# A change to a kernel

A Trainium2 kernel in raw Bass. Each change is traced through the code before it is run; then its result is given, and at the end why.

## The inputs

From the reference program:

~~~python
D_MODEL = 1024
BATCH = 1
SEQ = 1024
DEPTH = 1
CHUNK = 64
Q_BLOCK = 128
EPS = 1e-6
DA_HEADS = 4
DA_HEAD_DIM = 64
DA_V_DIM = 2 * DA_HEAD_DIM
DA_QK = DA_HEADS * 2 * DA_HEAD_DIM
DA_WIDTH = DA_HEADS * DA_V_DIM
GDN_HEADS = 4
GDN_K_DIM = 128
GDN_V_DIM = 128
GDN_QK = GDN_HEADS * GDN_K_DIM
GDN_WIDTH = GDN_HEADS * GDN_V_DIM
CONV_WIDTH = 4
N_BRANCHES = 2
D_IN = 2 * DA_QK + 2 * DA_WIDTH + 2 * GDN_QK + 2 * GDN_WIDTH + 2 * GDN_HEADS + N_BRANCHES * D_MODEL
kernel_name = "hybrid_diffattn_gdn_gated_merge"
_drawn_inputs = setup_inputs
def setup_inputs(seed: int = 0) -> dict:
    key = jax.random.key(seed)
    ks = jax.random.split(key, 16)
    f32 = jnp.float32
    x = jax.random.normal(ks[0], (BATCH, SEQ, D_MODEL), f32)
    norm_w = 1.0 + 0.02 * jax.random.normal(ks[1], (DEPTH, D_MODEL), f32)
    w_in = jax.random.normal(ks[2], (DEPTH, D_MODEL, D_IN), f32) * D_MODEL ** -0.5
    da_q_gain = 1.0 + 0.02 * jax.random.normal(ks[3], (DEPTH, DA_HEAD_DIM), f32)
    da_k_gain = 1.0 + 0.02 * jax.random.normal(ks[4], (DEPTH, DA_HEAD_DIM), f32)
    da_lambda = 0.1 * jax.random.normal(ks[5], (DEPTH, 4, DA_HEAD_DIM), f32)
    da_out_gain = 1.0 + 0.02 * jax.random.normal(ks[6], (DEPTH, DA_V_DIM), f32)
    gdn_conv_w = jax.random.normal(ks[7], (DEPTH, CONV_WIDTH, 2 * GDN_QK + GDN_WIDTH), f32) * CONV_WIDTH ** -0.5
    gdn_a_log = jnp.log(jax.random.uniform(ks[8], (DEPTH, GDN_HEADS), f32, 1.0, 16.0))
    dt = jnp.exp(jax.random.uniform(ks[9], (DEPTH, GDN_HEADS), f32, math.log(1e-3), math.log(1e-1)))
    gdn_dt_bias = dt + jnp.log(-jnp.expm1(-dt))
    gdn_norm_w = 1.0 + 0.02 * jax.random.normal(ks[10], (DEPTH, GDN_V_DIM), f32)
    w_up_da = jax.random.normal(ks[11], (DEPTH, DA_WIDTH, D_MODEL), f32) * DA_WIDTH ** -0.5
    w_up_gdn = jax.random.normal(ks[12], (DEPTH, GDN_WIDTH, D_MODEL), f32) * GDN_WIDTH ** -0.5
    w_out = jax.random.normal(ks[13], (DEPTH, D_MODEL, D_MODEL), f32) * D_MODEL ** -0.5
    return {"x": x, "norm_w": norm_w, "w_in": w_in, "da_q_gain": da_q_gain,
            "da_k_gain": da_k_gain, "da_lambda": da_lambda, "da_out_gain": da_out_gain,
            "gdn_conv_w": gdn_conv_w, "gdn_a_log": gdn_a_log, "gdn_dt_bias": gdn_dt_bias,
            "gdn_norm_w": gdn_norm_w, "w_up_da": w_up_da, "w_up_gdn": w_up_gdn, "w_out": w_out}
def setup_inputs(seed=0):
    import zlib
    import numpy as np
    out = dict(_drawn_inputs(seed))
    spreads = {}
    factors = {'norm_w': 3.653,
     'da_q_gain': 8.0,
     'da_k_gain': 8.0,
     'da_lambda': 3.821,
     'da_out_gain': 8.0,
     'gdn_norm_w': 8.0}
    for name, (base, spread) in spreads.items():
        noise = np.random.default_rng([zlib.crc32(name.encode()), seed]).standard_normal(out[name].shape)
        drawn = base * np.exp(spread * noise) if base else spread * noise
        out[name] = __import__('jax').numpy.asarray(drawn.astype(out[name].dtype))
    for name, factor in factors.items():
        out[name] = (out[name] * factor).astype(out[name].dtype)
    return out
~~~

## The kernel

This version passes the check below. Parts that the changes do not touch are left out, as marked.

~~~python
import math
from contextlib import ExitStack
import concourse.bass as bass
from concourse import mybir
F32 = mybir.dt.float32
F32R = mybir.dt.float32r
ALU = mybir.AluOpType
ACT = mybir.ActivationFunctionType
AX = mybir.AxisListType
P = 128
SEQ, DM = 1024, 1024
NT = SEQ // P
NK = DM // P
HALF = 512
CHUNK = 64
HEADS = 4
HD = 128
SUB = 64
# ... lines 19 to 28 left out
LEVELS = 3
NEG = -1.0e30
class Signal:
    def __init__(self, sem, per=1, lead=0):
        self.sem, self.per, self.lead = sem, per, lead
    def at(self, step, k=None):
        return step * self.per + (self.lead + (self.per if k is None else k))
def hybrid_block(nc, x, norm_w, w_in, da_q_gain, da_k_gain, da_lambda, da_out_gain, conv_w,
                 gdn_a_log, gdn_dt_bias, gdn_norm_w, w_up_da, w_up_gdn, w_out, out):
    ctx = ExitStack()
    with ctx:
        def sig(name, per=1, lead=0):
            return Signal(ctx.enter_context(nc.semaphore(name)), per, lead)
        def sb(scope, name, shape, dt=F32):
            return scope.enter_context(nc.sbuf_tensor(name, shape, dt))
# ... lines 44 to 54 left out
        ident = sb(ctx, "ident", [P, P])
        tri = sb(ctx, "tri", [P, P])
        all_ones = sb(ctx, "all_ones", [P, P])
        vec_rows = sb(ctx, "vec_rows", [64, P])
        vec = sb(ctx, "vec", [P, 64])
        half_conv = sb(ctx, "half_conv", [P, 12, TAPS])
        gain_b = sb(ctx, "gain_b", [P, 1])
        gain_a = sb(ctx, "gain_a", [P, 1])
        gain_qk = sb(ctx, "gain_qk", [P, 1])
        neg_lam = sb(ctx, "neg_lam", [P, 1])
        mask_lhs = sb(ctx, "mask_lhs", [P, P])
        neg_rows = sb(ctx, "neg_rows", [P, CHUNK])
        ones1 = sb(ctx, "ones1", [P, 1])
        token_scalars = sb(ctx, "token_scalars", [P, 8, NT, HEADS])
        a_dt = sb(ctx, "a_dt", [P, 2, HEADS])
        neg_half = sb(ctx, "neg_half", [P, 64])
        lam_rows = sb(ctx, "lam_rows", [P, 4, SUB])
        lam_junk = sb(ctx, "lam_junk", [P, SUB])
        lam_s = sb(ctx, "lam_s", [P, 4])
# ... lines 74 to 84 stand in the diff
        S = sb(scope_ab, "S", [P, HEADS, P])
        masks = sb(scope_ab, "masks", [P, 2, P])
        mask_neg = sb(scope_ab, "mask_neg", [P, P])
        unit = sb(scope_ab, "unit", [P, BLK])
        neg_unit = sb(scope_ab, "neg_unit", [P, 1])
        block_of = sb(scope_ab, "block_of", [P, N_BLK])
        even_odd = sb(scope_ab, "even_odd", [P, 2])
        scope = ExitStack()
        pre = sb(scope, "pre", [P, TAPS - 1 + SEQ])
        acc = sb(scope, "acc", [P, SEQ])
        th = sb(scope, "th", [P, SEQ])
        cw = sb(scope, "cw", [P, TAPS])
        ab_rows = sb(scope, "ab_rows", [8, SEQ])
        ab = sb(scope, "ab", [P, NT, 8])
        qk_st = sb(scope, "qk_st", [P, 2, 8, P])
# ... lines 100 to 105 left out
        scope = ExitStack()
# ... lines 107 to 110 left out
        at = sb(scope, "at", [P, 2, HEADS, P])
# ... lines 112 to 136 left out
        scope = ExitStack()
# ... lines 138 to 144 left out
        k_tok = sb(scope, "k_tok", [P, NT, 2, SUB])
# ... lines 146 to 159 left out
        scope = ExitStack()
# ... lines 161 to 165 left out
        scope = ExitStack()
        x_res = sb(scope, "x_res", [P, NT, DM])
        out_sb = sb(scope, "out_sb", [P, NT, DM])
        scope.close()
        m32 = zv[:, 0:8, :]
        vec_loaded = sig("vec_loaded")
        lam_loaded = sig("lam_loaded")
        ab_loaded = sig("ab_loaded")
        x_loaded = [sig(f"x_loaded{b}", 16) for b in range(NT)]
        consts_ready = sig("consts_ready")
        vec_T = sig("vec_T")
        vec_ready = sig("vec_ready")
        lam_sums = sig("lam_sums")
        lam_exp = sig("lam_exp")
        lam_ready = sig("lam_ready")
        row_sq_dve = sig("row_sq_dve")
# ... lines 182 to 188 stand in the diff
        w_loaded = [sig(f"w_loaded{b}", 16) for b in range(2)]
        w_hi_ready = sig("w_hi_ready")
        w_lo_ready = sig("w_lo_ready", lead=2)
        w_used = sig("w_used", lead=2)
        proj_half0 = sig("proj_half0")
        proj_out = sig("proj_out", 2, lead=2)
        conv_w_ready = sig("conv_w_ready")
        conv_acc = sig("conv_acc", TAPS, lead=TAPS)
        conv_th = sig("conv_th", lead=1)
        conv_done = sig("conv_done", lead=1)
        z_th_ready = sig("z_th_ready")
        z_silu = sig("z_silu", lead=1)
        ab_T = sig("ab_T")
        a2_dve = sig("a2_dve")
        a2_act = sig("a2_act")
# ... lines 204 to 289 left out
        m_hi_ready = sig("m_hi_ready")
        m_lo_ready = sig("m_lo_ready")
        x_res_loaded = sig("x_res_loaded", 16 * NT)
        out_mm = sig("out_mm", NT - 1)
        out_sum = sig("out_sum", NT, lead=NT)
        stored = sig("stored", 16)
        G_AB, G_ZB, G_FILL = 12, 13, 17
        G_QK = G_FILL + 2 * NT - 1
        G_C = G_QK + 2
        LAST_TILES = 3
        G_END = G_C + 4 * (HEADS - 1) + LAST_TILES
        PAIR_D = G_END
        PAIR_E = PAIR_D + NK
        passed = sig("passed")
        def settle(eng):
# ... lines 305 to 311 stand in the diff
        B_AT = {"state": 0, "products": 5, "v_new": 8, "update": 14, "X": 52, "Y4": 57, "X4": 62, "V4": 66, "out": 66,
                "Y5": 70, "X5": 75, "V5": 79, "Y6": 83, "V6": 87}
        def b_place(t, what):
            if t < 0:
                return 0 if what == "products" else B_AT[what] + B_FIRST - B_STEPS
            if t == NT - 1 and what == "out":
                return B_FIRST + t * B_STEPS + B_AT["X"]
            return B_FIRST + t * B_STEPS + B_AT[what]
        def b_events():
            events = []
            for g in range(B_TILES):
                events += [(48 * g + 24, "split", g, 0), (48 * g + 36, "take", g, 0),
                           (48 * g + 48, "take", g, 1), (48 * g + 48, "split", g, 1)]
            return events
        C_START, C_TILE = (24, 16, 8), (6, 5, 4, 3)
# ... lines 327 to 350 left out
        VEC_ROWS = [(0, conv_w[0].rearrange("w (c p) -> (w c) p", p=P)), (48, norm_w[0].rearrange("(k p) -> k p", p=P)),
                    (56, gdn_norm_w), (57, da_out_gain), (58, da_q_gain), (59, da_k_gain)]
# ... lines 353 to 361 left out
        def h_bank(n):
            return n if n < NK else (2 + n - NK if n < NK + 6 else n - NK - 4)
# ... lines 364 to 372 left out
        g_dram_rows = g_dram.ap().rearrange("t h n -> (t h) n")
        gate_b_flat = gate_b[:, :, :].rearrange("p n s -> p (n s)")
        block = ctx.enter_context(nc.Block())
        @block.sync
        def _(sp):
            def load_slab(pair, b, src):
                sp.wait_ge(w_lo_ready.sem, w_lo_ready.at(pair * 2 + (b - 2)))
                settle(sp)
                dst = w_raw[:, b, :]
                if len(src.shape) == 3:
                    dst = dst.rearrange("p (k n) -> p k n", k=src.shape[1])
                sp.dma_start(dst, src).then_inc(w_loaded[b].sem, 16)
            def load_tile(pair, col):
                for b in range(2):
                    load_slab(pair, b, w_in_k[:, 4 * b:4 * b + 4, bass.ds(col, P)])
# ... lines 388 to 398 stand in the diff
            sp.dma_start(a_dt[:, 1, :], gdn_dt_bias.broadcast_to([P, HEADS])).then_inc(ab_loaded.sem, 16)
            with sp.Fori(1, 12) as j:
                load_tile(j, j * P + COL_QB)
            load_tile(G_AB, COL_AB)
            with sp.Fori(0, HEADS) as j:
                load_tile(j + G_ZB, j * P + (COL_QB + 3 * WIDTH))
            def store_gate(t):
                sp.wait_ge(proj_out.sem, proj_out.at(t * 2 + (G_FILL + 1)))
                settle(sp)
                sp.dma_start(gate_dram_flat[bass.ds(t * P, P), :], gate_st[:, :]).then_inc(gate_stored.sem, 16)
            load_tile(G_FILL, COL_VA)
            load_tile(G_FILL + 1, COL_GATE)
            with sp.Fori(1, NT - 1) as t:
                load_tile(t * 2 + G_FILL, t * P + COL_VA)
                store_gate(t - 1)
# ... lines 414 to 418 left out
            with sp.Fori(1, HEADS) as h:
                load_tile(h * 4 + (G_C - 4), h * P + COL_QA)
                load_tile(h * 4 + (G_C - 3), h * P + COL_KA)
                for i in range(2):
                    load_tile(h * 4 + (G_C - 2 + i), h * P + (COL_GATE + DM + (HEADS * i - 1) * P))
            for i in range(2):
                load_tile(G_C + 4 * (HEADS - 1) + i, COL_GATE + DM + (HEADS * i + HEADS - 1) * P)
# ... lines 426 to 429 left out
            def load_gate(j, b):
                sp.wait_ge(gate_stored.sem, gate_stored.at(NT - 2))
                sp.wait_ge(c_y.sem, c_y.at(HEADS * NT - 1))
                sp.wait_ge(d_gated.sem, d_gated.at(j * 2 + (b - 2)))
                settle(sp)
                sp.dma_start(gate_a[:, b, :], gate_dram_flat[bass.ds((j * 2 + b) * P, P), :]).then_inc(gate_loaded[b].sem, 16)
            with sp.Fori(0, NK // 2 - 1) as j:
# ... lines 437 to 442 left out
            for c in range(2):
                for k in range(NK):
                    load_slab(PAIR_E + c * NK // 2 + k // 2, k % 2, w_out_k[:, k, c * HALF:(c + 1) * HALF])
                    for t in {7: [NT - 2, NT - 1]}.get(k, [k - 1] if k else []) if c == 0 else []:
                        sp.wait_ge(w_used.sem, w_used.at(PAIR_E * 2 - 1))
                        sp.wait_ge(d_gated.sem, d_gated.at(NK - 1))
                        sp.dma_start(x_res[:, t, :], x_t[:, t, :]).then_inc(x_res_loaded.sem, 16)
                    if c == 1:
                        sp.wait_ge(out_sum.sem, out_sum.at(0, k + 1))
                        sp.dma_start(out_t[:, k, 0:HALF], out_sb[:, k, 0:HALF]).then_inc(stored.sem, 16)
            for t in range(NT):
                sp.wait_ge(out_sum.sem, out_sum.at(1, t + 1))
                sp.dma_start(out_t[:, t, HALF:DM], out_sb[:, t, HALF:DM]).then_inc(stored.sem, 16)
            sp.wait_ge(stored.sem, stored.at(2 * NT - 1))
        @block.gpsimd
        def _(pool):
            made = [0]
            def link(ins):
                made[0] += 1
                ins.then_inc(consts_ready.sem, 1)
                pool.wait_ge(consts_ready.sem, made[0])
            pool.sem_inc(w_lo_ready.sem, w_lo_ready.lead)
            pool.sem_inc(qk_pow.sem, qk_pow.lead)
            link(pool.memset(ident[:, :], 0.0))
            link(pool.affine_select(out=ident[:, :], in_=ident[:, :], compare_op=ALU.not_equal, fill=1.0,
# ... lines 468 to 478 left out
            assert made[0] == N_CONSTS
# ... lines 480 to 483 left out
            def row_pow(t):
                pool.wait_ge(row_ms_ready.sem, row_ms_ready.at(t))
                pool.tensor_tensor(row_r[:, t:t + 1], row_ms[:, t:t + 1], neg_half[:, 0:1], ALU.pow)\
                    .then_inc(row_r_ready.sem, 1)
# ... lines 488 to 563 left out
                                       neg_half[:, 0:2 * NT], ALU.pow).then_inc(c_r.sem, 1)
                stream("start", 0)
                stream("start", 1)
                for t in range(NT):
                    stream("scores", t)
                    pool.wait_ge(c_oms.sem, c_oms.at(h * NT + t))
                    pool.tensor_tensor(at_s[:, 4:5], at_s[:, 3:4], neg_half[:, 0:1], ALU.pow).then_inc(c_opow.sem, 1)
                    stream("output", t)
            with pool.Fori(0, HEADS - 1) as h:
                head(h, False)
            head(HEADS - 1, True)
            with pool.Fori(0, NK) as p:
                for b in range(2):
                    split_lo(p + (PAIR_D + 1), b)
            with pool.Fori(0, NK - 1) as p:
                for b in range(2):
# ... lines 580 to 589 stand in the diff
            act.sem_inc(c_pT_sb.sem, c_pT_sb.lead)
            act.sem_inc(c_vtok.sem, c_vtok.lead)
            act.sem_inc(st_sq.sem, st_sq.lead)
            def split_hi(pair, b):
                act.wait_ge(w_loaded[b].sem, w_loaded[b].at(pair))
                act.wait_ge(w_used.sem, w_used.at(pair * 2 + (b - 2)))
# ... lines 596 to 632 stand in the diff
            act.activation(lam_s[:, 2:4], lam_s[:, 0:2], ACT.Exp).then_inc(lam_exp.sem, 1)
            def take_bank(dst, g, pair, half, func=ACT.Copy, scale=1.0):
                if half == 0:
                    act.wait_ge(proj_half0.sem, proj_half0.at(g))
                else:
                    act.wait_ge(w_used.sem, w_used.at(pair * 2 + 1))
                n = dst.shape[0]
                settle(act)
                act.activation(dst, PS[0:n, half, :], func, scale=scale).then_inc(proj_out.sem, 1)
            def conv_tile(g):
                split_hi(g + 1, 0)
                act.wait_ge(conv_acc.sem, conv_acc.at(g - 1))
                for half in range(2):
                    at = TAPS - 1 + half * HALF
                    take_bank(pre[:, at:at + HALF], g, g, half)
# ... lines 648 to 660 left out
            act.activation(log1p[:, 2, :, :], log1p[:, 1, :, :], ACT.Exp, scale=-1.0).then_inc(a2_act.sem, 1)
            act.activation(log1p[:, 7, :, :], ab[:, :, HEADS:2 * HEADS], ACT.Exp, scale=-1.0).then_inc(a2_act.sem, 1)
            def z_tile(j):
                split_hi(j + (G_ZB + 1), 0)
                for half in range(2):
# ... lines 666 to 668 left out
                    act.activation(sq8[:, half, :, :].rearrange("p c d -> p (c d)"), banks(2 + 2 * half), ACT.Square)\
# ... lines 670 to 676 left out
                act.activation(th[:, :], zv_flat[:, bass.ds(j * SEQ, SEQ)], ACT.Tanh, scale=0.5).then_inc(z_th_ready.sem, 1)
# ... lines 678 to 712 left out
            def decay_row(t):
# ... lines 714 to 720 left out
                act.activation(egl[:, t % 2, :], qd[:, :, P - 1], ACT.Copy).then_inc(eg_ready.sem, 1)
                if t + 1 < NT:
                    load_grow(t + 1)
            def take_X(t):
                act.wait_ge(x0_T.sem, x0_T.at(t))
                act.activation(X[:, :, :], bank4(2), ACT.Copy).then_inc(x0_ready.sem, 1)
            def take_Y(t, n):
                act.wait_ge(y_mm.sem, y_mm.at(t, n))
                rows = slice(CHUNK, P) if n == LEVELS else slice(0, P)
                act.activation(Y[rows, :], PS[rows, 3, 0:HEADS * CHUNK], ACT.Copy).then_inc(y_ready.sem, 1)
            def take_V(t, n):
                act.wait_ge(v_mm.sem, v_mm.at(t, n))
                level = 3 + n
                act.activation(halves(V[:, :, :], level, 1), halves(bank4(5), level, 1), ACT.Copy).then_inc(v_ready.sem, 1)
            def take_corner(t):
                act.wait_ge(v_mm.sem, v_mm.at(t, LEVELS))
                act.activation(V[0:CHUNK, :, CHUNK:P], PS[0:CHUNK, 4, 0:HEADS * CHUNK].rearrange("p (h n) -> p h n", h=HEADS),
                               ACT.Copy, scale=-1.0).then_inc(v_ready.sem, 1)
            def scaled_k(t):
# ... lines 740 to 742 left out
                for h in range(HEADS):
                    act.activation(k_tail[:, t % 2, h, :], bank4(2)[:, h, :], ACT.Copy, scale=token_scalars[:, 4, t, h:h + 1])\
                        .then_inc(kv_scaled.sem, 1)
            def scaled_v(t):
# ... lines 747 to 751 left out
                for h in range(HEADS):
                    act.activation(v_in[:, h, :], bank4(3)[:, h, :], ACT.Copy, scale=token_scalars[:, 2, t, h:h + 1])\
                        .then_inc(kv_scaled.sem, 1)
            def take_v_new(t):
# ... lines 756 to 758 left out
                act.activation(v_new[:, :, :], bank4(7), ACT.Copy).then_inc(vnew_ready.sem, 1)
            def out_squares(t):
                act.wait_ge(o_mm.sem, o_mm.at(t))
                for h in range(HEADS):
                    if h == 0 and t > 0:
                        act.wait_ge(on_T.sem, on_T.at(t - 1))
                    act.activation(on_b[:, h, :], bank4(6)[:, h, :], ACT.Square, accum_out=o_ss[:, h:h + 1])\
# ... lines 766 to 804 left out
            def head(h, last):
# ... lines 806 to 820 left out
                for s in (1, 0):
                    act.wait_ge(c_kT1.sem, c_kT1.at(h, 2 - s))
                    act.activation(qk_sq[:, s, :], banks(4 - 2 * s), ACT.Square).then_inc(c_sq.sem, 1)
                act.wait_ge(c_z.sem, h + 1)
                settle(act)
                act.activation(z_th[:, :], zv_flat[:, bass.ds(h * SEQ + 8 * SEQ, SEQ)], ACT.Tanh, scale=0.5)\
# ... lines 827 to 830 left out
                act.activation(v_tok[:, :, :].rearrange("p t d -> p (t d)"), banks(6), ACT.Copy).then_inc(c_vtok.sem, 1)
                act.wait_ge(c_kT2.sem, c_kT2.at(h))
                act.activation(k_hi[:, :], banks(2), ACT.Copy, scale=gain_qk[:, 0:1]).then_inc(c_kT.sem, 1)
                def exps(t):
# ... lines 835 to 838 left out
                    for m in range(2):
                        act.activation(prob[:, m, 0:n], banks(2 + 2 * m)[:, 0:n], ACT.Exp, bias=nm[:, m:m + 1],
                                       scale=r_qk[:, 0, t, m:m + 1], accum_out=l_sum[:, m:m + 1]).then_inc(c_p.sem, 1)
                exps(0)
                stream("start", 1)
                for t in range(NT):
# ... lines 845 to 848 left out
                    act.activation(probT[:, 0:t + 1, :].rearrange("p t d -> p (t d)"), banks(6)[:, 0:n], ACT.Copy)\
# ... lines 850 to 854 left out
                    act.activation(o_junk[:, :], PS[:, 6, 0:P], ACT.Square, accum_out=at_s[:, 0:1]).then_inc(c_oss.sem, 1)
# ... lines 856 to 861 left out
            for i, half, k in Y_ORDER:
                toks = slice(half * HALF, (half + 1) * HALF)
                act.activation(y_hi[:, 4 * i + k, toks], zv[:, (8, 0)[i] + k, toks], ACT.Copy).then_inc(yhi_ready.sem, 1)
            def round_m(n):
                act.wait_ge(d_gated.sem, d_gated.at(n))
                settle(act)
                act.activation(h_hi_flat[:, bass.ds(n * SEQ, SEQ)], zv_flat[:, bass.ds(n * SEQ, SEQ)], ACT.Copy, scale=0.5)\
                    .then_inc(m_hi_ready.sem, 1)
            split_hi(PAIR_D + 1, 0)
            split_hi(PAIR_D + 1, 1)
            with act.Fori(1, NK) as n:
                split_hi(n + (PAIR_D + 1), 0)
                round_m(n - 1)
                split_hi(n + (PAIR_D + 1), 1)
            act.wait_ge(d_gated.sem, d_gated.at(NK - 1))
            act.activation(h_hi[:, NK - 1, :], m32[:, NK - 1, :], ACT.Copy, scale=0.5).then_inc(m_hi_ready.sem, 1)
            with act.Fori(0, NK - 1) as p:
                for b in range(2):
                    split_hi(p + (PAIR_E + 1), b)
        @block.tensor
        def _(pe):
            pe.sem_inc(w_used.sem, w_used.lead)
            for s_ in (c_kT1, c_pT, c_o, st_T):
                pe.sem_inc(s_.sem, s_.lead)
# ... lines 886 to 909 stand in the diff
                yield None
                pe.matmul(dst, w, lo, start=False, stop=False)
                yield None
                mm = pe.matmul(dst, lo_w, hi, start=False, stop=last)
                yield mm
            def projection(g, pair, first=False):
                order = [(0, 0), (1, 0), (0, 1), (1, 1)] if first else [(0, 0), (0, 1), (1, 0), (1, 1)]
                for kh, half in order:
                    pe.wait_ge(w_lo_ready.sem, w_lo_ready.at(pair * 2 + kh))
                    if kh == 0:
                        pe.wait_ge(proj_out.sem, proj_out.at(g - 1, half + 1))
                    for k in range(4):
                        if first:
                            pe.wait_ge(h_lo_ready.sem, h_lo_ready.at(half * NK + 4 * kh + k))
                        cols = slice(k * P, (k + 1) * P)
                        toks = slice(half * HALF, (half + 1) * HALF)
                        steps = three_passes(PS[:, half, :], w_hi[:, kh, cols], w_lo[:, kh, cols],
                                             h_hi[:, 4 * kh + k, toks], h_lo[:, 4 * kh + k, toks],
                                             kh == 0 and k == 0, kh == 1 and k == 3)
                        for mm in steps:
                            if mm is not None and k == 3:
                                if half == 1:
                                    mm.then_inc(w_used.sem, 1)
                                elif kh == 1:
                                    mm.then_inc(proj_half0.sem, 1)
                            yield
            def whole(steps):
                for _ in steps:
                    pass
            def take(steps, n):
# ... lines 940 to 954 stand in the diff
                fill = projection(j + G_ZB, j + G_ZB)
                take(fill, 12)
                if between is not None:
                    between()
                take(fill, 14)
                for b in range(2):
                    pe.wait_ge(st_ready.sem, st_ready.at(j * 2 + b))
                    pe.wait_ge(st_sq.sem, st_sq.at(j * 2 + (b - 2)))
                    for c in range(8):
                        last = pe.transpose(PS[:, 2 + 2 * b + c // 4, (c % 4) * P:(c % 4 + 1) * P], qk_st[:, b, c, :], ident[:, :])
                    last.then_inc(st_T.sem, 1)
                    take(fill, 6 if b == 0 else 48)
            def ab_transposes():
                pe.wait_ge(proj_out.sem, proj_out.at(G_AB))
                for t in range(NT):
                    last = pe.transpose(PS[:, 6, t * 8:(t + 1) * 8], ab_rows[:, t * P:(t + 1) * P], ident[0:8, 0:8])
# ... lines 971 to 997 left out
            def products(t):
# ... lines 999 to 1004 left out
                each_head(lambda h: pe.transpose(bank4(2)[:, h, :], k(h), ident[:, :]), kv_T)
                each_head(lambda h: pe.transpose(bank4(3)[:, h, :], v(h), ident[:, :]), kv_T)
# ... lines 1007 to 1029 left out
            def out_transpose(t):
# ... lines 1031 to 1033 left out
                each_head(lambda h: pe.transpose(bank4(7)[:, h, :], on_b[:, h, :], ident[:, :]), on_T)
            def first_X(t):
                pe.wait_ge(v0_ready.sem, v0_ready.at(t))
                pe.wait_ge(kv_scaled.sem, kv_scaled.at(t, HEADS))
                each_head(lambda h: pe.transpose(bank4(2)[:, h, :], V[:, h, :], ident[:, :]), x0_T)
# ... lines 1039 to 1055 left out
            def level_V(t, n):
                pe.wait_ge(x_ready.sem, x_ready.at(t, n))
                each_head(lambda h: pe.transpose(bank4(5)[:, h, :], X[:, h, :], ident[:, :]), v_mm)
# ... lines 1059 to 1104 left out
            def qk_transposes(h):
                pe.wait_ge(c_p.sem, c_p.at(h * NT - 1))
                pe.wait_ge(proj_out.sem, proj_out.at(h * 4 + (G_C - 3)))
                for s in (1, 0):
                    for t in range(NT):
                        mm = pe.transpose(PS[:, 4 - 2 * s + t // 4, (t % 4) * P:(t % 4 + 1) * P],
                                          qk_raw[:, s, t * P:(t + 1) * P], ident[:, :])
                    mm.then_inc(c_kT1.sem, 1)
            def out_transpose(st):
                pe.wait_ge(c_on.sem, c_on.at(st))
                pe.transpose(PS[:, 7, 0:P], on_a[:, :], ident[:, :]).then_inc(c_oT.sem, 1)
            def head(h, last):
# ... lines 1117 to 1120 left out
                for t in range(NT):
                    mm = pe.transpose(PS[:, 6 + t // 4, (t % 4) * P:(t % 4 + 1) * P], v_st[:, t * P:(t + 1) * P], ident[:, :])
                mm.then_inc(c_vT.sem, 1)
                take(fill, start[1])
                pe.wait_ge(c_ktok.sem, c_ktok.at(h))
                for t in range(NT):
                    mm = pe.transpose(PS[:, 2 + t // 4, (t % 4) * P:(t % 4 + 1) * P],
                                      k_tok[:, t, :, :].rearrange("p s d -> p (s d)"), ident[:, :])
                mm.then_inc(c_kT2.sem, 1)
# ... lines 1130 to 1133 left out
                def scores(t):
                    n = (t + 1) * P
                    q_cols = slice(t * P, (t + 1) * P)
                    rows = [slice(m * SUB, (m + 1) * SUB) for m in range(2)]
                    pe.wait_ge(c_p.sem, c_p.at(h * NT + t - 1, 2))
                    for at in range(0, n, HALF):
                        to = min(at + HALF, n)
                        for q, k, first in ((q_hi, k_hi, True), (q_hi, k_lo, False), (q_lo, k_hi, False)):
                            for m in range(2):
                                pe.matmul(PS[:, 2 + 2 * m + at // HALF, 0:to - at], q[rows[m], q_cols], k[rows[m], at:to],
                                          start=first, stop=False, skip_group_check=True)
                    end = (n - 1) % HALF + 1
                    for m in range(2):
                        pe.matmul(PS[:, 2 + 2 * m + (n - 1) // HALF, end - CHUNK:end], mask_lhs[rows[m], :],
                                  neg_rows[rows[m], :], start=False, stop=True, skip_group_check=True)\
                            .then_inc(c_s.sem, 1)
                scores(0)
                for t in range(NT):
# ... lines 1152 to 1163 left out
                    for k in range(t + 1):
                        mm = pe.transpose(PS[:, 6 + k // 4, (k % 4) * P:(k % 4 + 1) * P], prob_c[:, k * P:(k + 1) * P], ident[:, :])
                    mm.then_inc(c_pT.sem, 1)
                    take(fill, tile[2])
                    pe.wait_ge(c_pT_sb.sem, c_pT_sb.at(st))
                    for k in range(t + 1):
                        mm = pe.matmul(PS[:, 6, 0:P], probT[:, k, :], v_tok[:, k, :], start=(k == 0), stop=(k == t))
                    mm.then_inc(c_o.sem, 1)
# ... lines 1172 to 1185 left out
            with pe.Fori(0, NK) as n:
                for i in range(2):
                    pe.wait_ge(w_lo_ready.sem, w_lo_ready.at(n * 2 + (PAIR_D * 2 + i)))
                    for half in range(2):
                        pe.wait_ge(d_gated.sem, d_gated.at(n - 1, 1 + half + 2 * i))
                        for k in range(4):
                            pe.wait_ge(ylo_ready.sem, ylo_ready.at(Y_ORDER.index((i, half, k))))
                            cols, toks = slice(k * P, (k + 1) * P), slice(half * HALF, (half + 1) * HALF)
                            for mm in three_passes(PS[:, 2 + 2 * i + half, :], w_hi[:, i, cols], w_lo[:, i, cols],
                                                   y_hi[:, 4 * i + k, toks], y_lo[:, 4 * i + k, toks], k == 0, k == 3):
                                if mm is not None and k == 3:
                                    mm.then_inc((d_up if half == 0 else w_used).sem, 1)
            pe.wait_ge(proj_out.sem, proj_out.at(G_END - 1))
            with pe.Fori(0, 2) as c:
                for k in range(NK):
# ... lines 1201 to 1204 left out
                    for t in order:
# ... lines 1206 to 1212 left out
                        mm = pe.matmul(PS[:, t, :], h_lo[:, k, toks], w_hi[:, b, :], start=False, stop=(k == NK - 1))
                        if t == order[-1]:
                            mm.then_inc(w_used.sem, 1)
                        elif k == NK - 1:
                            mm.then_inc(out_mm.sem, 1)
        @block.vector
        def _(dve):
            for s_ in (conv_acc, conv_done, z_silu, c_z, c_ms, st_sum, c_pc, c_on, c_y, d_gated, out_sum):
                dve.sem_inc(s_.sem, s_.lead)
            def channel_parameters():
                dve.wait_ge(vec_T.sem, 1)
                dve.tensor_copy(vec[:, 0:60], PS[:, 7, 0:60]).then_inc(vec_ready.sem, 1)
                dve.wait_ge(vec_ready.sem, 1)
                dve.tensor_scalar(half_conv[:, :, :].rearrange("p c w -> p w c"),
                                  vec[:, 0:48].rearrange("p (w c) -> p w c", c=12), 0.5, None, ALU.mult).then_inc(vec_ready.sem, 1)
                dve.tensor_scalar(gain_b[:, :], vec[:, 56:57], 0.5, None, ALU.mult).then_inc(vec_ready.sem, 1)
                dve.tensor_scalar(gain_a[:, :], vec[:, 57:58], 0.5 * (1.0 - LAMBDA_INIT), None, ALU.mult).then_inc(vec_ready.sem, 1)
                dve.scalar_tensor_tensor(out=gain_qk[:, :], in0=vec[:, 58:59], scalar=SUB ** -0.5, in1=vec[:, 59:60],
# ... lines 1231 to 1244 stand in the diff
                dve.wait_ge(h_hi_ready.sem, h_hi_ready.at(n))
                dve.scalar_tensor_tensor(out=h_lo[:, k, toks], in0=PS[:, h_bank(n), :], scalar=vec[:, 48 + k:49 + k],
                                         in1=h_hi[:, k, toks].bitcast(F32), op0=ALU.mult, op1=ALU.subtract)\
# ... lines 1248 to 1268 stand in the diff
                    dve.wait_ge(lam_sums.sem, 1)
                dve.tensor_tensor_reduce(lam_junk[:, :], lam_rows[:, 2 * i, :], lam_rows[:, 2 * i + 1, :], 1.0, 0.0,
                                         ALU.mult, ALU.add, lam_s[:, i:i + 1]).then_inc(lam_sums.sem, 1)
            dve.wait_ge(lam_exp.sem, 1)
            dve.tensor_tensor(neg_lam[:, :], lam_s[:, 3:4], lam_s[:, 2:3], ALU.subtract).then_inc(lam_ready.sem, 1)
            dve.wait_ge(lam_ready.sem, 1)
            dve.tensor_scalar(neg_lam[:, :], neg_lam[:, :], -LAMBDA_INIT, None, ALU.add).then_inc(lam_ready.sem, 1)
            dve.wait_ge(consts_ready.sem, N_CONSTS)
            dve.reduce_sum(unit[:, :], ident[:, :].rearrange("p (b i) -> p i b", i=BLK), AX.X).then_inc(units_ready.sem, 1)
            dve.reduce_sum(block_of[:, :], ident[:, :].rearrange("p (b i) -> p b i", i=BLK), AX.X).then_inc(units_ready.sem, 1)
            dve.tensor_scalar(mask_neg[:, :], tri[:, :], -1.0, -NEG, ALU.add, ALU.mult).then_inc(units_ready.sem, 1)
            dve.wait_ge(units_ready.sem, 3)
            dve.tensor_scalar(neg_unit[:, :], unit[:, 0:1], -1.0, None, ALU.mult).then_inc(units_ready.sem, 1)
            dve.reduce_sum(even_odd[:, :], block_of[:, :].rearrange("p (q e) -> p e q", e=2), AX.X).then_inc(units_ready.sem, 1)
            dve.wait_ge(h_lo_ready.sem, h_lo_ready.at(2 * NK - 1))
            dve.memset(pre[:, 0:TAPS - 1], 0.0).then_inc(pre_zero.sem, 1)
            dve.wait_ge(pre_zero.sem, 1)
            dve.wait_ge(vec_ready.sem, 5)
            with dve.Fori(0, 12) as c:
# ... lines 1288 to 1292 left out
                for tap in range(TAPS):
                    src = pre[:, tap:tap + SEQ]
                    if tap == 0:
                        ins = dve.tensor_scalar(acc[:, :], src, cw[:, 0:1], None, ALU.mult)
                    else:
                        dve.wait_ge(conv_acc.sem, conv_acc.at(c, tap))
                        ins = dve.scalar_tensor_tensor(out=acc[:, :], in0=src, scalar=cw[:, tap:tap + 1], in1=acc[:, :],
                                                       op0=ALU.mult, op1=ALU.add)
                    ins.then_inc(conv_acc.sem, 1)
                dve.wait_ge(conv_th.sem, conv_th.at(c))
                dve.scalar_tensor_tensor(out=conv_flat[:, bass.ds(c * SEQ, SEQ)], in0=th[:, :], scalar=1.0, in1=acc[:, :],
                                         op0=ALU.add, op1=ALU.mult).then_inc(conv_done.sem, 1)
# ... lines 1305 to 1309 left out
            def z_tile(j):
                for b in range(2):
# ... lines 1312 to 1316 left out
                    dve.tensor_scalar(qk_ms[:, b, :], qk_ms[:, b, :], EPS, None, ALU.add).then_inc(st_sum.sem, 1)
                dve.wait_ge(z_th_ready.sem, z_th_ready.at(j))
                z = zv_flat[:, bass.ds(j * SEQ, SEQ)]
                dve.scalar_tensor_tensor(out=z, in0=th[:, :], scalar=1.0, in1=z, op0=ALU.add, op1=ALU.mult)\
# ... lines 1321 to 1335 left out
            link(dve.tensor_tensor(L[0], ab[:, :, 0:HEADS], bc(a_dt[:, 1, :]), ALU.add))
# ... lines 1337 to 1340 left out
            link(dve.tensor_scalar(L[3], L[2], 2.0, None, ALU.add))
# ... lines 1342 to 1344 left out
            link(dve.tensor_scalar(L[5], L[4], 2.0 / 15, 2.0 / 13, ALU.mult, ALU.add))
            for n in (11, 9, 7, 5, 3, 1):
                link(dve.tensor_tensor(L[5], L[5], L[4], ALU.mult))
                link(dve.tensor_scalar(L[5], L[5], 2.0 / n, None, ALU.add))
            link(dve.tensor_tensor(L[5], L[5], L[3], ALU.mult))
            link(dve.scalar_tensor_tensor(out=L[5], in0=L[0], scalar=0.0, in1=L[5], op0=ALU.max, op1=ALU.add))
            link(dve.scalar_tensor_tensor(out=T[6], in0=L[5], scalar=-1.0, in1=bc(a_dt[:, 0, :]), op0=ALU.mult, op1=ALU.mult))
            assert done[0] == A2_G, done[0]
            link(dve.tensor_scalar(L[6], L[7], 1.0, None, ALU.add))
# ... lines 1354 to 1386 left out
            def rest(t):
                dve.wait_ge(kv_scaled.sem, kv_scaled.at(t))
                dve.wait_ge(ks_mm.sem, ks_mm.at(t))
                for h in range(HEADS):
                    dve.scalar_tensor_tensor(out=r_in[:, h, :], in0=bank4(7)[:, h, :], scalar=scalar(3, t, h), in1=v_in[:, h, :],
                                             op0=ALU.mult, op1=ALU.add).then_inc(r_ready.sem, 1)
# ... lines 1393 to 1395 left out
            def triangles(t):
# ... lines 1397 to 1408 left out
                dve.scalar_tensor_tensor(out=u_diag[:, :, :], in0=u_quad[:, :, BLK:2 * BLK], scalar=even_odd[:, 1:2],
                                         in1=u_diag[:, :, :], op0=ALU.mult, op1=ALU.add).then_inc(u_diag_ready.sem, 1)
# ... lines 1411 to 1417 left out
            def first_column(t):
# ... lines 1419 to 1422 left out
                dve.scalar_tensor_tensor(out=v_diag[:, :, 1:BLK], in0=u_rows[0][:, :, :], scalar=neg_unit[:, 0:1],
                                         in1=unit[:, 1:BLK].unsqueeze(1).broadcast_to([P, HEADS, BLK - 1]),
                                         op0=ALU.mult, op1=ALU.add).then_inc(v_diag_ready.sem, 1)
# ... lines 1426 to 1441 left out
            def carried(t):
                dve.wait_ge(s_mm.sem, s_mm.at(t))
                if t > 0:
                    dve.wait_ge(sg_ready.sem, sg_ready.at(t))
                    dve.tensor_tensor(S[:, :, :], Sg[:, :, :], bank4(7), ALU.add).then_inc(s_ready.sem, 1)
                else:
                    dve.tensor_copy(S[:, :, :], bank4(7)).then_inc(s_ready.sem, 1)
            def out_mean(t):
# ... lines 1450 to 1455 left out
                dve.tensor_scalar(o_ms[:, :], o_ms[:, :], 1.0 / HD, EPS, ALU.mult, ALU.add).then_inc(o_ms_ready.sem, 1)
# ... lines 1457 to 1501 left out
            def head(h):
# ... lines 1503 to 1507 left out
                for s in (1, 0):
                    dve.wait_ge(c_sq.sem, c_sq.at(h, 2 - s))
                    ms = r_ms[:, s, :, :].rearrange("p t s -> p (t s)")
                    dve.reduce_sum(ms, qk_sq[:, s, :].rearrange("p (n d) -> p n d", d=SUB), AX.X).then_inc(c_ms.sem, 1)
                    dve.wait_ge(c_ms.sem, c_ms.at(h, 3 - 2 * s))
                    dve.tensor_scalar(ms, ms, 1.0 / SUB, EPS, ALU.mult, ALU.add).then_inc(c_ms.sem, 1)
                dve.wait_ge(c_r.sem, c_r.at(h, 1))
                dve.wait_ge(c_kT1.sem, c_kT1.at(h))
                dve.tensor_tensor(k_tok[:, :, :, :], banks(2).rearrange("p (t s d) -> p t s d", s=2, d=SUB),
                                  r_qk[:, 1, :, :].unsqueeze(3).broadcast_to([P, NT, 2, SUB]), ALU.mult)\
# ... lines 1518 to 1520 left out
                dve.scalar_tensor_tensor(out=z, in0=z_th[:, :], scalar=1.0, in1=z, op0=ALU.add, op1=ALU.mult)\
# ... lines 1522 to 1536 left out
                def combine(t):
# ... lines 1538 to 1549 left out
                    dve.scalar_tensor_tensor(out=prob_c[:, 0:n], in0=prob[:, 1, 0:n], scalar=at_s[:, 8:9],
                                             in1=prob[:, 0, 0:n], op0=ALU.mult, op1=ALU.add).then_inc(c_pc.sem, 1)
                maxima(0)
                combine(0)
                for t in range(NT):
# ... lines 1555 to 1561 left out
                    dve.tensor_scalar(at_s[:, 3:4], at_s[:, 2:3], EPS, None, ALU.add).then_inc(c_oms.sem, 1)
# ... lines 1563 to 1588 left out
            def merge(n, gates_b):
# ... lines 1590 to 1592 left out
                for i, g in enumerate((g_a, g_b)):
                    if i == 0 and n < NK - 1:
                        dve.wait_ge(gate_loaded[n % 2].sem, gate_loaded[n % 2].at(n // 2))
                    for half in range(2):
# ... lines 1597 to 1600 left out
                        dve.scalar_tensor_tensor(out=g[half], in0=g[half], scalar=1.0, in1=PS[:, 2 + 2 * i + half, :],
                                                 op0=ALU.add, op1=ALU.mult).then_inc(d_gated.sem, 1)
                    if i == 0 and n > 0:
                        m_rest(n - 1)
                for half in range(2):
                    dve.wait_ge(d_gated.sem, d_gated.at(n, 3 + half))
                    dve.tensor_tensor(zv_flat[:, bass.ds(n * SEQ + half * HALF, HALF)], g_a[half], g_b[half], ALU.add)\
# ... lines 1608 to 1612 left out
            for c in range(2):
                for t in range(NT):
# ... lines 1615 to 1619 left out
                    dve.tensor_tensor(out_sb[:, t, cols], PS[:, t, :], x_res[:, t, cols], ALU.add).then_inc(out_sum.sem, 1)
_INS = ["x", "norm_w", "w_in", "da_q_gain", "da_k_gain", "da_lambda", "da_out_gain", "gdn_conv_w",
        "gdn_a_log", "gdn_dt_bias", "gdn_norm_w", "w_up_da", "w_up_gdn", "w_out"]
def kernel(**inputs):
# ... lines 1624 to 1628 left out
    for name in _INS:
        a = _np.ascontiguousarray(inputs[name])
        arrays[f"in_{name}"] = a
        args.append(nc.dram_tensor(f"in_{name}", a.shape, F32, kind="ExternalInput").ap())
    args.append(nc.dram_tensor("out_0", (1, SEQ, DM), F32, kind="ExternalOutput").ap())
# ... lines 1634 to 1636 left out
~~~

## The check

Each version is built for the chip and then run in the instruction-level simulator with its race detector on. The run must end, and the outputs must be finite and agree with the reference within bounds. A version can fail by a data race, a semaphore race, a deadlock, NaN or inf, wrong values, a read of memory that it has not written, or a refusal by the build. The simulator fills memory that was never written with NaN and refuses most reads of bytes that still belong to an earlier tile.

## Change 1, to the kernel above

~~~diff
--- before.py
+++ after.py
@@ -74,11 +74,11 @@
         PS = ctx.enter_context(nc.psum_tensor("PS", [P, 8, HALF], F32))
         scope = ExitStack()
         x_in = sb(scope, "x_in", [P, NT, DM])
-        diag_r = sb(scope, "diag_r", [P, NT, P])
         row_sq = sb(scope, "row_sq", [P, NT])
         row_ms = sb(scope, "row_ms", [P, NT])
         row_r = sb(scope, "row_r", [P, NT])
-        sq_junk = sb(scope, "sq_junk", [P, 2, DM])
+        sq_junk = sb(scope, "sq_junk", [P, 3, DM])
+        act_junk = sb(scope, "act_junk", [P, 1])
         scope.close()
         scope_ab = ExitStack()
         conv_out = sb(scope_ab, "conv_out", [P, 12, SEQ])
@@ -182,7 +182,9 @@
         row_sq_act = sig("row_sq_act")
         row_ms_ready = sig("row_ms_ready")
         row_r_ready = sig("row_r_ready")
-        diag_ready = sig("diag_ready")
+        x_scaled = sig("x_scaled")
+        table_ready = sig("table_ready")
+        norm_loaded = sig("norm_loaded")
         xT_ready = sig("xT_ready")
         h_hi_ready = sig("h_hi_ready")
         h_lo_ready = sig("h_lo_ready")
@@ -305,7 +307,7 @@
             eng.sem_inc(passed.sem, 1)
         A2_ABS, A2_G, A2_DECAY, A2_ALL = 4, 24, 28, 34
         N_CONSTS, N_UNITS = 11, 5
-        WARM = 10
+        WARM = 14
         Y_ORDER = [(i, half, k) for i in range(2) for half in range(2) for k in range(4)]
         B_TILES = 2 * NT + 1
         B_FIRST, B_STEPS = 122, 90
@@ -388,11 +390,17 @@
             sp.sem_inc(gate_stored.sem, gate_stored.lead)
             def load_x(t):
                 sp.dma_start(x_in[:, t, :], x_rows[t * P:(t + 1) * P, :]).then_inc(x_loaded[t].sem, 16)
+            def load_vec(row, col, src):
+                sp.dma_start(vec_rows[row:row + src.shape[0], col:col + src.shape[1]], src).then_inc(vec_loaded.sem, 16)
             for t in range(NT // 2):
                 load_x(t)
             load_tile(0, COL_QB)
             for t in range(NT // 2, NT):
                 load_x(t)
+            for row, rows in VEC_ROWS:
+                load_vec(row, 0, rows)
+            for row, rows in ((58, da_q_gain), (59, da_k_gain)):
+                load_vec(row, SUB, rows)
             sp.dma_start(lam_rows[:, :, :].rearrange("p a b -> p (a b)"),
                           da_lambda.rearrange("o a b -> o (a b)").broadcast_to([P, 4 * SUB])).then_inc(lam_loaded.sem, 16)
             sp.dma_start(a_dt[:, 0, :], gdn_a_log.broadcast_to([P, HEADS])).then_inc(ab_loaded.sem, 16)
@@ -580,10 +588,9 @@
                     split_lo(p + (PAIR_E + 1), b)
         @block.scalar
         def _(act):
-            for row, src in VEC_ROWS:
-                act.dma_start(vec_rows[row:row + src.shape[0], 0:src.shape[1]], src).then_inc(vec_loaded.sem, 16)
-            for row, src in ((58, da_q_gain), (59, da_k_gain)):
-                act.dma_start(vec_rows[row:row + 1, SUB:P], src).then_inc(vec_loaded.sem, 16)
+            act.dma_start(vec[:, 48:56], norm_w[0].rearrange("(k p) -> p k", p=P), allow_slow_non_contiguous=True).then_inc(norm_loaded.sem, 16)
+            act.wait_ge(consts_ready.sem, 2)
+            act.activation(act_junk[:, :], ident[:, 0:1], ACT.Square).then_inc(table_ready.sem, 1)
             act.sem_inc(proj_out.sem, proj_out.lead)
             act.sem_inc(conv_th.sem, conv_th.lead)
             act.sem_inc(c_p.sem, c_p.lead)
@@ -596,37 +603,26 @@
                 act.activation(w_hi[:, b, :], w_raw[:, b, :], ACT.Copy).then_inc(w_hi_ready.sem, 1)
             def square_rows(t):
                 act.wait_ge(x_loaded[t].sem, x_loaded[t].at(0))
-                act.activation(sq_junk[:, 1, :], x_in[:, t, :], ACT.Square, accum_out=row_sq[:, t:t + 1])\
+                act.activation(sq_junk[:, t % 2, :], x_in[:, t, :], ACT.Square, accum_out=row_sq[:, t:t + 1])\
                     .then_inc(row_sq_act.sem, 1)
-                act.wait_ge(row_sq_act.sem, row_sq_act.at(t // 2))
-            def diagonal(t):
-                act.wait_ge(row_r_ready.sem, row_r_ready.at(t))
-                act.activation(diag_r[:, t, :], ident[:, :], ACT.Copy, scale=row_r[:, t:t + 1]).then_inc(diag_ready.sem, 1)
             def round_h(n):
                 half, k = n // NK, n % NK
                 act.wait_ge(xT_ready.sem, xT_ready.at(n))
                 if n == 0:
-                    act.wait_ge(vec_ready.sem, 1)
+                    act.wait_ge(norm_loaded.sem, 16)
                 act.activation(h_hi[:, k, half * HALF:(half + 1) * HALF], PS[:, h_bank(n), :], ACT.Copy,
                                scale=vec[:, 48 + k:49 + k]).then_inc(h_hi_ready.sem, 1)
-            square_rows(1)
-            diagonal(0)
-            diagonal(1)
-            square_rows(3)
-            diagonal(2)
-            diagonal(3)
+            for t in range(1, NT // 2):
+                if t == 3:
+                    act.wait_ge(row_sq_act.sem, row_sq_act.at(0))
+                square_rows(t)
             for b in range(2):
                 split_hi(0, b)
-            square_rows(5)
-            for n in range(NK):
-                round_h(n)
-                if n == 1:
-                    square_rows(7)
-                    diagonal(4)
-                    diagonal(5)
-                if n == 2:
-                    diagonal(6)
-                    diagonal(7)
+            for t in range(NT // 2, NT):
+                act.wait_ge(row_sq_act.sem, row_sq_act.at(t - 3))
+                square_rows(t)
+                round_h(2 * (t - NT // 2))
+                round_h(2 * (t - NT // 2) + 1)
             for n in range(NK, 2 * NK):
                 round_h(n)
             act.wait_ge(lam_sums.sem, 2)
@@ -886,24 +882,21 @@
             pe.wait_ge(consts_ready.sem, 2)
             for n in range(WARM):
                 pe.matmul(PS[:, n % 2, 0:P], ident[:, :], ident[:, :], start=True, stop=True)
-            def scaled_transpose(t, n):
+            def transpose_x(t, n):
                 half, k = n // NK, n % NK
-                return pe.matmul(PS[:, h_bank(n), (t % 4) * P:(t % 4 + 1) * P], x_in[:, t, k * P:(k + 1) * P],
-                                 diag_r[:, t, :], start=True, stop=True)
+                return pe.transpose(PS[:, h_bank(n), (t % 4) * P:(t % 4 + 1) * P], x_in[:, t, k * P:(k + 1) * P], ident[:, :])
             def first_half():
                 for t in range(NT // 2):
-                    pe.wait_ge(diag_ready.sem, diag_ready.at(t))
-                    if t == 0:
-                        pe.wait_ge(vec_ready.sem, 1)
+                    pe.wait_ge(x_scaled.sem, x_scaled.at(t))
                     for k in range(NK):
-                        mm = scaled_transpose(t, k)
+                        mm = transpose_x(t, k)
                         if t == NT // 2 - 1:
                             mm.then_inc(xT_ready.sem, 1)
             def second_half(k):
-                pe.wait_ge(diag_ready.sem, diag_ready.at(NT - 1))
+                pe.wait_ge(x_scaled.sem, x_scaled.at(NT - 1))
                 pe.wait_ge(h_lo_ready.sem, h_lo_ready.at(k + 2))
                 for t in range(NT // 2, NT):
-                    mm = scaled_transpose(t, NK + k)
+                    mm = transpose_x(t, NK + k)
                 mm.then_inc(xT_ready.sem, 1)
             def three_passes(dst, w, lo_w, hi, lo, first, last):
                 pe.matmul(dst, w, hi, start=first, stop=False)
@@ -940,15 +933,16 @@
                 for _ in range(n):
                     next(steps, None)
             first_tile = projection(0, 0, first=True)
-            pe.wait_ge(vec_loaded.sem, 16 * (len(VEC_ROWS) + 2))
-            pe.transpose(PS[:, 7, 0:60], vec_rows[0:60, :], ident[0:60, 0:60]).then_inc(vec_T.sem, 1)
-            pe.wait_ge(consts_ready.sem, N_CONSTS)
             first_half()
             take(first_tile, 6)
             for k in range(NK):
                 take(first_tile, 3)
                 second_half(k)
             whole(first_tile)
+            pe.wait_ge(consts_ready.sem, N_CONSTS)
+            pe.wait_ge(vec_loaded.sem, 16 * (len(VEC_ROWS) + 2))
+            pe.wait_ge(h_lo_ready.sem, h_lo_ready.at(2 * NK - 1))
+            pe.transpose(PS[:, 7, 0:60], vec_rows[0:60, :], ident[0:60, 0:60]).then_inc(vec_T.sem, 1)
             with pe.Fori(1, G_ZB) as g:
                 whole(projection(g, g))
             def z_tile(j, between=None):
@@ -1231,14 +1225,17 @@
                                          op0=ALU.mult, op1=ALU.mult).then_inc(vec_ready.sem, 1)
             def square_rows(t):
                 dve.wait_ge(x_loaded[t].sem, x_loaded[t].at(0))
-                dve.tensor_tensor_reduce(sq_junk[:, 0, :], x_in[:, t, :], x_in[:, t, :], 1.0, 0.0, ALU.mult, ALU.add,
+                dve.tensor_tensor_reduce(sq_junk[:, 2, :], x_in[:, t, :], x_in[:, t, :], 1.0, 0.0, ALU.mult, ALU.add,
                                          row_sq[:, t:t + 1]).then_inc(row_sq_dve.sem, 1)
-                dve.wait_ge(row_sq_dve.sem, row_sq_dve.at(t // 2))
+                dve.wait_ge(row_sq_dve.sem, row_sq_dve.at(0))
             def mean_square(t):
-                if t % 2:
-                    dve.wait_ge(row_sq_act.sem, row_sq_act.at(t // 2))
+                if t > 0:
+                    dve.wait_ge(row_sq_act.sem, row_sq_act.at(t - 1))
                 dve.tensor_scalar(row_ms[:, t:t + 1], row_sq[:, t:t + 1], 1.0 / DM, EPS, ALU.mult, ALU.add)\
                     .then_inc(row_ms_ready.sem, 1)
+            def scale_rows(t):
+                dve.wait_ge(row_r_ready.sem, row_r_ready.at(t))
+                dve.tensor_scalar(x_in[:, t, :], x_in[:, t, :], row_r[:, t:t + 1], None, ALU.mult).then_inc(x_scaled.sem, 1)
             def rest_of_h(n):
                 half, k = n // NK, n % NK
                 toks = slice(half * HALF, (half + 1) * HALF)
@@ -1248,21 +1245,18 @@
                     .then_inc(h_lo_ready.sem, 1)
             square_rows(0)
             mean_square(0)
+            for t in range(NT // 2):
+                scale_rows(t)
+                mean_square(t + 1)
+            for n in range(NK):
+                rest_of_h(n)
+                if n % 2 == 0:
+                    scale_rows(NT // 2 + n // 2)
+                    if n < 6:
+                        mean_square(NT // 2 + 1 + n // 2)
+            for n in range(NK, 2 * NK):
+                rest_of_h(n)
             channel_parameters()
-            mean_square(1)
-            square_rows(2)
-            mean_square(2)
-            mean_square(3)
-            square_rows(4)
-            mean_square(4)
-            mean_square(5)
-            rest_of_h(0)
-            rest_of_h(1)
-            square_rows(6)
-            mean_square(6)
-            mean_square(7)
-            for n in range(2, 2 * NK):
-                rest_of_h(n)
             dve.wait_ge(lam_loaded.sem, 16)
             for i in range(2):
                 if i:
~~~

### Trace

**Step 1: the hunks in order.**
- Buffers: `diag_r` (4096 B per partition) goes, `sq_junk` grows from 2 to 3 slots (8192 to 12288 B), `act_junk` [P,1] is new. All lie in the scope closed before `conv_out`.
- Semaphores: `diag_ready` goes; `x_scaled`, `table_ready`, `norm_loaded` arrive.
- `WARM` goes from 10 to 14, matmuls into banks 0 and 1.
- SP takes the eight `vec_rows` loads on `vec_loaded`.
- ACT loads `vec[:, 48:56]` by DMA and runs a dummy Square into `act_junk`.
- ACT now squares rows 1 to 7 with junk slots `t % 2`; the diagonals go; `round_h(0)` waits on `norm_loaded`.
- PE uses `pe.transpose` of scaled `x_in`; the `vec_rows` transpose into bank 7 moves after the first tile.
- DVE squares row 0 only, computes each mean, scales `x_in` in place, and runs `channel_parameters()` last.

**Step 2: space and overlay.** The old scope is 32768+4096+96+8192 = 45152 B. The new one is 32768+96+12288+4 = 45156 B before padding. `conv_out`, first of the next scope, is 12*1024*4 = 49152 B and covers either, so growth is confined to bytes already in use later.

**Step 3: row statistics.** Does each mean see its square? `mean_square(t)` waits `row_sq_act.at(t - 1)`, which is value t. ACT squares 1, 2, 3, ... so the t-th increment belongs to row t. For t=1 the wait is 1, for t=4 it is 4, for t=7 it is 7. Row 0 is covered by `row_sq_dve.at(0)` = 1. The column counts agree.

**Step 4: junk slots on ACT.** Row 1 uses slot 1 and row 2 slot 0. Row 3 reuses slot 1 after `row_sq_act.at(0)` = 1, so row 1 is complete. Row 4 reuses slot 0 after at(1) = 2 (row 2). Row 7 reuses slot 1 after at(4) = 5 (row 5). DVE alone has slot 2. Every reuse has a completion wait.

**Step 5: in-place scaling.** Can DVE overwrite `x_in[:, t]` while ACT squares it? `scale_rows(t)` waits `row_r_ready.at(t)`, incremented by `row_pow(t)` after `row_ms_ready.at(t)`, itself after row t's square completed. For t=0 the reader is DVE, which waited its own semaphore. The pointer scalar `row_r[:, t:t + 1]` is [P,1] fp32 in SBUF, written before `row_r_ready`. DMA arrival reaches DVE through the same chain. PE reads only after `x_scaled.at(t)`, and the second half waits value 8, all rows scaled. The accesses are ordered.

**Step 6: does the interleaving close a cycle?** ACT does squares 1 to 3, `split_hi(0, b)`, square 4, rounds 0,1, square 5, rounds 2,3, square 6, rounds 4,5, square 7, rounds 6,7. DVE does scales 0 to 3, with mean 4 at the end of that loop; it needs square 4, which precedes round 0. PE's first half needs only `x_scaled` 4, then gives `xT_ready` 1 to 8. DVE at n=0 does rest 0, scale 4, mean 5 (needs square 5, after rounds 0,1, whose banks are ready). At n=2 it needs square 6, after rounds 2,3. At n=4 it needs square 7, after rounds 4,5. At n=6 it scales row 7. PE's `take(first_tile, 6)` needs h_lo 0 and 1; the next three steps need h_lo 2; `second_half(0)` then needs `x_scaled` 8, which DVE reaches without it. In the last trip PE needs h_lo(9), from `second_half(1)` long done. Pool's exact interleave of `split_lo` and `row_pow` is left out; `split_hi(0, b)` still precedes the later rows' squares, as the former order had it.

**Step 7: PSUM banks.** `h_bank` gives 0 to 7, then 2 to 7 for n=8 to 13, then 2, 3. `second_half(k)` waits `h_lo_ready.at(k + 2)`: k=0 reuses bank 2 after n=2 is read; k=6 reuses bank 2 after n=8; k=7 bank 3 after n=9. `h_lo_ready` implies ACT's read too, since DVE waited `h_hi_ready`. Projection half 0 writes bank 0 after h_lo 0, half 1 writes bank 1 after h_lo 8. The transposes are fp32 in and fp32 out, with the operand and identity both in SBUF. WARM matmuls precede on PE, and the Trainium skill's TensorE page states that matmuls complete in program order.

**Step 8: the moved vector transpose.** Bank 7 last held n=13. PE waits `h_lo_ready.at(2 * NK - 1)` = 16, so both readers are finished. `vec_loaded` counts 6+2 loads, 128, and the wait is 16*8 = 128. The old `vec_ready` wait on PE protected bank 7 from `first_half`; now that half runs earlier. The printed next work uses banks 0 and 1, then z tiles 2 to 5 and `ab` bank 6; later bank 7 work follows the conv stage, for which DVE first drains bank 7 and waits `vec_ready` 5.

**Step 9: two writers of `vec[:, 48:56]`.** The DMA writes norm weights; `tensor_copy(vec[:, 0:60], ...)` rewrites the same columns with the same values. ACT waits `norm_loaded` 16 before round 0, and DVE inherits it through `h_hi_ready`. Could the rewrite meet an ACT read of the scale? It follows `vec_T`, behind h_lo 16, behind all sixteen `h_hi_ready`. Layout: "(k p) -> p k" puts norm_w[k*128+p] at column 48+k, as transposed row 48+k does. The 4-byte runs are slow, 1024 elements, but far from the descriptor limit. Whether the builder takes `allow_slow_non_contiguous` is not shown in the printed lines.

**Step 10: tail waits.** ACT waits `lam_sums` 2 after all rounds; DVE reaches it after `channel_parameters()`, which needs `vec_T`, which needs `whole(first_tile)`. That tile needs pair 0 weights and h_lo 16, and `proj_out.at(-1, ...)` is 1 or 2, met by the lead of 2. ACT owes nothing further. SP issues the vector loads with no wait beyond weights of pair 0, met by `w_lo_ready` lead 2.

**Step 11: overlay readers.** `conv_out` c=0 overwrites row 0 of `x_in` after DVE waited h_lo 16, which implies all PE transposes. `sq_junk` is finished since DVE waited `row_sq_act` 7. `act_junk`, near byte 45152, falls under `conv_out[:, 11, :]`. Nothing waits on `table_ready`. However, the dummy Square is ACT's first activation, and DVE has waited on many later ACT completions. The Trainium skill's PSUM page calls the ScalarE queue strict FIFO, with engine-attached updates at completion. The order rests on that FIFO, not on a wait of its own, so some risk remains. Its input `ident` is finished at `consts_ready` 2, the value PE also uses.

**Step 12: weighing.** No printed line yields a cycle, a wrong count or stale data. Scaling before an exact-copy transpose gives the same h within rounding. The riskiest new access is the in-place write of `x_in[:, t, :]`, closed by `dve.wait_ge(row_r_ready.sem, row_r_ready.at(t))`; second is `act_junk` under `conv_out`, resting on ACT order. The forecast is a pass.

Verdict before the run: it passes the check (chance of passing: 77 in 100).

### Result

The version passed the check. It also gave the right result on a Trainium2 chip.

## Why change 1 passed

A near version failed with a data race:

~~~text
RaceCondition: Single-core race (core 0)
WRITE(sq_junk) without proper synchronization with prior op WRITE(sq_junk) which is DVE instruction #1, but this WRITE is only synchronized with DVE instructions through #0.
Prior Instruction I-5954 : DVE TENSOR_TENSOR_REDUCE wait:S[x_loaded0]>=16 out=[dt.float32@sq_junk_set:[[2048, 128], [1, 1024]], dt.float32@row_sq_set:[[8, 128], [1, 1]]] in=[dt.float32@x_in_set:[[8192, 128], [1, 1024]], dt.float32@x_in_set:[[8192, 128], [1, 1024]], 0, 1] isa_opcode=174 verify=True op_name=TENSOR_TENSOR_REDUCE rd1_en=True subdim=0 shape=CustomDveShape.TTSS imm2=0.0 row=1 perf_max=0 stateful=False 
[cut]
~~~

From that version to this one:

~~~diff
--- before.py
+++ after.py
@@ -78,5 +78,5 @@
         row_ms = sb(scope, "row_ms", [P, NT])
         row_r = sb(scope, "row_r", [P, NT])
-        sq_junk = sb(scope, "sq_junk", [P, 2, DM])
+        sq_junk = sb(scope, "sq_junk", [P, 3, DM])
         act_junk = sb(scope, "act_junk", [P, 1])
         scope.close()
@@ -1226,5 +1226,5 @@
             def square_rows(t):
                 dve.wait_ge(x_loaded[t].sem, x_loaded[t].at(0))
-                dve.tensor_tensor_reduce(sq_junk[:, 0, :], x_in[:, t, :], x_in[:, t, :], 1.0, 0.0, ALU.mult, ALU.add,
+                dve.tensor_tensor_reduce(sq_junk[:, 2, :], x_in[:, t, :], x_in[:, t, :], 1.0, 0.0, ALU.mult, ALU.add,
                                          row_sq[:, t:t + 1]).then_inc(row_sq_dve.sem, 1)
                 dve.wait_ge(row_sq_dve.sem, row_sq_dve.at(0))
~~~

The easiest place to break was the scratch output of the squares. ACT now squares rows 1 to 7 into `sq_junk[:, t % 2, :]`, so row 2 writes slot 0. Ahead of that write ACT waits only on `consts_ready`, `x_loaded[1]` and `x_loaded[2]`, none of which DVE raises. Its `row_sq_act.at(0)` wait comes at row 3, and it never waits on `row_sq_dve`. DVE squares row 0 with nothing ordering it against ACT. The line that keeps this right is `dve.tensor_tensor_reduce(sq_junk[:, 2, :], ...)`, together with the third slot in `[P, 3, DM]`: DVE's scratch is disjoint from both ACT slots.

The near version had two slots and DVE on slot 0. Its message names DVE instruction #1, the `TENSOR_TENSOR_REDUCE` waiting `x_loaded0`, with `sq_junk` row step 2048, against another WRITE of `sq_junk` synchronized only through DVE #0. The instruction of that other write is cut off. DVE writes `sq_junk` only once, so the other write is one of ACT's Squares into slot 0, and row 2 is the first of them.

In the kernel before the change, DVE used slot 0 and ACT slot 1 throughout, which kept them apart. The deciding rule, that two engines' writes to the same bytes need an ordering even if nobody reads them, comes from the message; the slot numbers come from the code.

The trace in hindsight. The forecast was right. Step 4 decided it: "DVE alone has slot 2", with ACT's reuse waits given as 1, 2 and 5 for rows 3, 4 and 7; the code gives 3 and 4 for rows 5 and 6, which the step did not list. Step 12 ranked the in-place `x_in` write and `act_junk` as riskiest; the near version shows that slot sharing was as easily broken. The pass settles step 9's doubt whether the builder takes `allow_slow_non_contiguous`. For the checker it also settles step 11's doubt about `act_junk` under `conv_out`; the chip run gave right values, which does not prove that ordering. Step 6 rested in part on Pool's left-out `split_lo` and `row_pow` order, and the pass shows no deadlock there.

To carry over. When work moves between engines and a scratch buffer starts rotating slots, list every engine's writes per slot: a junk output nobody reads still needs a slot of its own or a wait between the engines.
